# A change to a kernel

A Trainium2 kernel in raw Bass. Each change is traced through the code before it is run; then its result is given, and at the end why.

## The inputs

From the reference program:

~~~python
D_MODEL = 1024
BATCH = 1
SEQ = 512
DEPTH = 2
HEAD_DIM = 64
FOX_HEADS = 6
SB_HEADS = 6
MLA_HEADS = 4
MLA_Q_RANK = 256
MLA_KV_RANK = 128
MLA_NOPE_DIM = 64
MLA_ROPE_DIM = 32
MLA_V_DIM = 64
ROPE_THETA = 10000.0
FOX_WIDTH = FOX_HEADS * HEAD_DIM
SB_WIDTH = SB_HEADS * HEAD_DIM
MLA_WIDTH = MLA_HEADS * MLA_V_DIM
MIX_WIDTH = FOX_WIDTH + MLA_WIDTH + SB_WIDTH
Q_BLOCK = 128
IN_SPLITS = (FOX_WIDTH, FOX_WIDTH, FOX_WIDTH, FOX_HEADS,
             MLA_Q_RANK, MLA_KV_RANK, MLA_ROPE_DIM,
             SB_WIDTH, SB_WIDTH, SB_WIDTH)
IN_COLS = sum(IN_SPLITS)
PEER_HEADS = 8
PEER_N_KEYS = 128
PEER_N_EXPERTS = PEER_N_KEYS * PEER_N_KEYS
PEER_TOPK = 16
PEER_QUERY_DIM = 256
PEER_HALF = PEER_QUERY_DIM // 2
PEER_CHUNK = 128
NORM_EPS = 1e-6
kernel_name = "hybrid_fox_mla_stickbreak_peer"
_drawn_inputs = setup_inputs
def setup_inputs(seed: int = 0) -> dict:
    key = jax.random.key(seed)
    ks = jax.random.split(key, 20)
    f32 = jnp.float32
    def nrm(k, shape, scale):
        return jax.random.normal(k, shape, f32) * scale
    def gain(k, shape):
        return 1.0 + 0.02 * jax.random.normal(k, shape, f32)
    return {
        "x": nrm(ks[0], (BATCH, SEQ, D_MODEL), 1.0),
        "attn_norm_g": gain(ks[1], (DEPTH, D_MODEL)),
        "w_in": nrm(ks[2], (DEPTH, D_MODEL, IN_COLS), D_MODEL ** -0.5),
        "fgate_b": 3.0 + 0.1 * jax.random.normal(ks[3], (DEPTH, FOX_HEADS), f32),
        "mla_q_norm_g": gain(ks[4], (DEPTH, MLA_Q_RANK)),
        "w_uq": nrm(ks[5], (DEPTH, MLA_Q_RANK, MLA_HEADS * (MLA_NOPE_DIM + MLA_ROPE_DIM)), MLA_Q_RANK ** -0.5),
        "mla_kv_norm_g": gain(ks[6], (DEPTH, MLA_KV_RANK)),
        "w_ukv": nrm(ks[7], (DEPTH, MLA_KV_RANK, MLA_HEADS * (MLA_NOPE_DIM + MLA_V_DIM)), MLA_KV_RANK ** -0.5),
        "out_norm_fox": gain(ks[8], (DEPTH, FOX_WIDTH)),
        "out_norm_mla": gain(ks[9], (DEPTH, MLA_WIDTH)),
        "out_norm_sb": gain(ks[10], (DEPTH, SB_WIDTH)),
        "w_out": nrm(ks[11], (DEPTH, MIX_WIDTH, D_MODEL), MIX_WIDTH ** -0.5),
        "ffn_norm_g": gain(ks[12], (DEPTH, D_MODEL)),
        "peer_w_query": nrm(ks[13], (DEPTH, D_MODEL, PEER_HEADS * PEER_QUERY_DIM), D_MODEL ** -0.5),
        "peer_keys1": nrm(ks[14], (DEPTH, PEER_N_KEYS, PEER_HALF), PEER_HALF ** -0.5),
        "peer_keys2": nrm(ks[15], (DEPTH, PEER_N_KEYS, PEER_HALF), PEER_HALF ** -0.5),
        "peer_u": nrm(ks[16], (DEPTH, PEER_N_EXPERTS, D_MODEL), D_MODEL ** -0.5),
        "peer_v": nrm(ks[17], (DEPTH, PEER_N_EXPERTS, D_MODEL), PEER_HEADS ** -0.5),
        "final_norm_g": gain(ks[18], (D_MODEL,)),
    }
def setup_inputs(seed=0):
    import zlib
    import numpy as np
    out = dict(_drawn_inputs(seed))
    spreads = {}
    factors = {'mla_q_norm_g': 3.091,
     'out_norm_mla': 9.199,
     'final_norm_g': 24.437,
     'out_norm_fox': 7.949,
     'out_norm_sb': 7.988,
     'ffn_norm_g': 4.346}
    for name, (base, spread) in spreads.items():
        noise = np.random.default_rng([zlib.crc32(name.encode()), seed]).standard_normal(out[name].shape)
        drawn = base * np.exp(spread * noise) if base else spread * noise
        out[name] = __import__('jax').numpy.asarray(drawn.astype(out[name].dtype))
    for name, factor in factors.items():
        out[name] = (out[name] * factor).astype(out[name].dtype)
    return out
~~~

## The kernel

This version passes the check below. Parts that the changes do not touch are left out, as marked.

~~~python
from contextlib import ExitStack
import numpy as np
import concourse.bass as bass
from concourse import mybir
F32 = mybir.dt.float32
BF16 = mybir.dt.bfloat16
U32 = mybir.dt.uint32
ALU = mybir.AluOpType
ACT = mybir.ActivationFunctionType
AX = mybir.AxisListType
P = 128
D = 1024
SEQ = 512
DEPTH = 2
TILES = SEQ // P
STEPS = DEPTH * TILES
KC = D // P
HD = 64
FH, MH, SH = 6, 4, 6
# ... lines 20 to 22 left out
NOPE, ROPE = 64, 32
MD = NOPE + ROPE
EPS = 1e-6
NEG = -1e30
GONE = -3.0e38
PH = 8
NK = 128
TOPK = 16
EXPERTS = NK * NK
PICKS = PH * TOPK
C_FQ, C_FK, C_FV, C_FL = 0, FW, 2 * FW, 3 * FW
C_CQ = C_FL + FH
# ... lines 35 to 38 left out
BLOCKS = ([("in", c, WMAX) for c in (C_FQ, C_FK, C_FV, C_CQ, C_SQ, C_SK, C_SV)]
          + [("out", c, min(WMAX, D - c)) for c in range(0, D, WMAX)]
          + [("q", g * D + c, min(WMAX, D - c)) for g in range(2) for c in range(0, D, WMAX)])
NB = len(BLOCKS)
WSLOTS = 2
BLOCK_FILLS = ["fq", "fk", "fv", "cc", "sq", "sk", "sv", "wo0", "wo1", "wo2"] + [f"wq{i}" for i in range(6)]
assert NB % WSLOTS == 0
K_ID, K_MASK, K_LT, K_IOTA, K_ROPE = 0, 128, 128 + 897, 256 + 897, 272 + 897
# ... lines 47 to 52 stand in the diff
PE = G - VE
GROUPS = PICKS // G
ITS = GROUPS // 2
HEAD_POINTS = [1, 3, 5, 7, 9, 10, 11, 12, 13, 14, 15]
POINTS = (["norm", "fk", "fv", "cc", "sk", "sv", "cum", "lat", "kvup"]
          + [f"head{i}" for i in HEAD_POINTS] + ["y", "z", "wo", "ffn"]
          + ["g0a", "g0b", "g0c", "g0d", "g1a", "g1b", "g1c", "g1d"])
assert len(POINTS) == GROUPS, len(POINTS)
class Places:
    def __init__(self):
        self.p = 0
    def next(self, label):
        assert POINTS[self.p % GROUPS] == label, (POINTS[self.p % GROUPS], label)
        self.p += 1
        return (self.p - 1) % GROUPS
class Ring:
# ... lines 69 to 73 left out
    def slot(self, label):
        return self.labels.index(label) % self.bufs
# ... lines 76 to 83 left out
PA = Ring(2, [("fq", "a"), ("fk", "a"), ("fv", "a"), ("cc", "v"), ("kf", "v"), ("sq", "a"), ("sk", "a"),
# ... lines 85 to 87 left out
PB = Ring(2, [("hT0", "v"), ("hT1", "v"), ("ncT", "v"), ("cqT", "v"), ("qTm", "a"), ("kTm", "a")]
# ... lines 89 to 91 left out
DVE_LINKS = 89
ACT_LINKS = 26
def trunk(nc, x_d, w_in, fgate_b, attn_gT, lat_gT, out_gT, ffn_g, final_g, w_uq, w_ukv, w_out,
          w_q, keys_T, u_d, v_d, consts_d, out_d):
    with ExitStack() as ctx:
        def sb(name, shape, dt=F32):
            return ctx.enter_context(nc.sbuf_tensor(name, shape, dt))
        def sem(name):
            return ctx.enter_context(nc.semaphore(name))
        x_all = sb("x_all", [P, TILES, D])
# ... lines 102 to 105 left out
        h_dot = sb("h_dot", [P, D])
        kT_fox = sb("kT_fox", [P, FH // 2, SEQ])
        kT_sb = sb("kT_sb", [P, SH // 2, SEQ])
        kT_mla = sb("kT_mla", [MD, MH, SEQ])
# ... lines 110 to 112 left out
        qT_fox = sb("qT_fox", [P, FH // 2, P])
        qT_sb = sb("qT_sb", [P, SH // 2, P])
        qT_mla = sb("qT_mla", [MD, MH, P])
        ffn_gain = sb("ffn_gain", [P, DEPTH, D])
# ... lines 117 to 123 left out
        consts = sb("consts", [P, KW])
        w_ring = sb("w_ring", [P, WSLOTS, KC, WMAX])
        w_kf = sb("w_kf", [P, KC, ROPE + FH])
        mask = sb("mask", [P, SEQ + 1])
        scr = sb("scr", [P, 6, SEQ])
        c_all = sb("c_all", [P, TILES + 1, FH])
        c_cur = sb("c_cur", [P, FH])
        ncT = sb("ncT", [FH, SEQ])
        fl = sb("fl", [P, 4, FH])
        stat = sb("stat", [P, 32])
# ... lines 134 to 139 left out
        best = sb("best", [P, PH, TOPK])
        pos = sb("pos", [P, 4, TOPK], U32)
        gsum = sb("gsum", [P, 2, PH])
        ids = sb("ids", [P, 2 * PICKS], U32)
        gates = sb("gates", [P, 2 * PICKS])
        ids_f = sb("ids_f", [P, PICKS])
        layer_off = sb("layer_off", [P, DEPTH])
# ... lines 147 to 158 left out
        sc = scr[:, 0:2, :]
        pr = scr[:, 2:4, :]
        pt = scr[:, 4:6, :]
# ... lines 162 to 168 left out
        ident = consts[:, K_ID:K_ID + P]
        low_tri = consts[:, K_LT:K_LT + P]
        iota16 = consts[:, K_IOTA:K_IOTA + TOPK]
        acc = ctx.enter_context(nc.psum_tensor("acc", [P, D], F32))
        pa = ctx.enter_context(nc.psum_tensor("pa", [P, 2, SEQ], F32))
        pb = ctx.enter_context(nc.psum_tensor("pb", [P, 2, SEQ], F32))
        yp = ctx.enter_context(nc.psum_tensor("yp", [P, D], F32))
        s_load = sem("s_load")
# ... lines 177 to 180 left out
        pa_free = {e: sem(f"pa_free_{e}") for e in "av"}
        pb_free = {e: sem(f"pb_free_{e}") for e in "av"}
        py_free = {e: sem(f"py_free_{e}") for e in "av"}
        s_dve, s_act = sem("s_dve"), sem("s_act")
        s_past = {e: sem(f"s_past_{e}") for e in ("pe", "act", "dve", "pool")}
        s_ss = sem("s_ss")
        s_ln = sem("s_ln")
        s_var = sem("s_var")
        s_h = sem("s_h")
# ... lines 190 to 199 left out
        s_p = sem("s_p")
# ... lines 201 to 206 left out
        s_ids = sem("s_ids")
# ... lines 208 to 218 left out
        s_acc_free = sem("s_acc_free")
        s_fin = sem("s_fin")
        s_out = sem("s_out")
        block = ctx.enter_context(nc.Block())
        def bc(ap2, axis, count):
            return ap2.unsqueeze(axis).to_broadcast(
                [*ap2.shape[:axis], count, *ap2.shape[axis:]])
        LOADS = []
        @block.sync
        def _(sp):
            def load(dst, src):
                sp.dma_start(dst, src).then_inc(s_load, 16)
# ... lines 231 to 243 left out
            def weights(n):
                layer = n // TILES
# ... lines 246 to 264 left out
            sp.wait_ge(s_ids, STEPS)
            sp.dma_start(ffn_gain[:, 0, :], final_g.unsqueeze(0).to_broadcast([P, D])).then_inc(s_load, 16)
            for t in range(TILES):
                sp.wait_ge(s_fin, t + 1)
                sp.dma_start(out_d[0, t * P:(t + 1) * P, :], x_all[:, t, :]).then_inc(s_out, 16)
            sp.wait_ge(s_out, 16 * TILES)
        NLOADS = 16 * len(LOADS)
        @block.gpsimd
        def _(pool):
            for b in (kT_fox, kT_sb, kT_mla, v_fox, v_sb, v_mla, c_all, ncT, zero_bf):
                nc.gpsimd.memset(b[:], 0.0).then_inc(s_zero, 1)
            for l in range(DEPTH):
                nc.gpsimd.memset(layer_off[:, l:l + 1], float(l * EXPERTS)).then_inc(s_zero, 1)
            def rows_of_u(m, it, q):
                pool.wait_ge(s_dot, m * PICKS + it * R + (q + 1) * G)
                pool.sem_inc(s_past["pool"], 1)
                nc.gpsimd.tensor_copy(stage_u[:, q * G:q * G + G],
                                      ids[:, bass.ds((m % 2) * PICKS + it * R + q * G, G)]).then_inc(s_stage_u, 1)
                pool.wait_ge(s_stage_u, m * GROUPS + it * 2 + q + 1)
                pool.sem_inc(s_past["pool"], 1)
                for j in range(q * G, q * G + G):
                    pool.indirect_dma_start(
                        out=u_ring[:, j, :], out_offset=None, in_=u_d,
                        in_offset=bass.IndirectOffsetOnAxis(ap=stage_u[:, j:j + 1], axis=0)).then_inc(s_u[j], 16)
            def rows_of_v(m, it, q):
                pool.wait_ge(s_mm, (m * GROUPS + it * 2 + q + 1) * PE)
                pool.wait_ge(s_axpy, (m * GROUPS + it * 2 + q + 1) * VE)
                pool.sem_inc(s_past["pool"], 1)
                nc.gpsimd.tensor_copy(stage_v[:, q * G:q * G + G],
                                      ids[:, bass.ds((m % 2) * PICKS + it * R + q * G, G)]).then_inc(s_stage_v, 1)
                pool.wait_ge(s_stage_v, m * GROUPS + it * 2 + q + 1)
                pool.sem_inc(s_past["pool"], 1)
                for j in range(q * G, q * G + G):
                    pool.indirect_dma_start(
                        out=v_ring[:, j, :], out_offset=None, in_=v_d,
                        in_offset=bass.IndirectOffsetOnAxis(ap=stage_v[:, j:j + 1], axis=0)).then_inc(s_v[j], 16)
            with pool.Fori(0, STEPS) as m:
                pool.wait_ge(s_ids, m + 1)
                pool.sem_inc(s_past["pool"], 1)
# ... lines 304 to 312 left out
        def _(pe):
# ... lines 314 to 317 left out
            def past():
                pe.sem_inc(s_past["pe"], 1)
            def transposes(n, label, srcs, rows=P):
                fill(n, PB, "pb", pb_free, label)
                past()
                for i, s in enumerate(srcs):
                    mm = nc.tensor.transpose(pb[0:rows, PB.slot(label), i * P:(i + 1) * P], s, ident)
                return mm
            def weights(n, i):
                pe.wait_ge(s_w[i % WSLOTS], (n * (NB // WSLOTS) + i // WSLOTS + 1) * 16)
            def cols_T(n, i, label):
# ... lines 329 to 332 left out
                for j in range(w // P):
                    for c in range(KC):
                        mm = nc.tensor.matmul(pa[:, PA.slot(label), j * P:(j + 1) * P],
                                              w_ring[:, i % WSLOTS, c, j * P:(j + 1) * P], hT[:, c, :],
                                              start=(c == 0), stop=(c == KC - 1))
                mm.then_inc(pa_full, 1)
            def rows_of(n, i, label):
# ... lines 340 to 343 left out
                for c in range(KC):
                    mm = nc.tensor.matmul(pa[:, PA.slot(label), 0:w], hT[:, c, :], w_ring[:, i % WSLOTS, c, 0:w],
                                          start=(c == 0), stop=(c == KC - 1))
                mm.then_inc(pa_full, 1)
            def mixer(n):
                tile, layer = n % TILES, n // TILES
                pe.wait_ge(s_h, 4 * n + 1)
# ... lines 351 to 353 left out
                pe.wait_ge(pb_free["v"], PB.done(n, "hT1"))
# ... lines 355 to 364 left out
                for c in range(KC):
                    mm = nc.tensor.matmul(pa[:, PA.slot("kf"), 0:ROPE + FH], hT[:, c, :], w_kf[:, c, :],
                                          start=(c == 0), stop=(c == KC - 1))
                mm.then_inc(pa_full, 1)
# ... lines 369 to 381 left out
                transposes(n, "ncT", [c_cur[:]], rows=FH).then_inc(pb_full, 1)
                rows(n, "sv")
                pe.wait_ge(s_h, 4 * n + 2)
                transposes(n, "cqT", [lat[:, i * P:(i + 1) * P] for i in range(3)]).then_inc(pb_full, 1)
                rows(n, "cum")
                pe.wait_ge(pb_free["v"], PB.done(n, "cqT"))
                fill(n, PA, "pa", pa_free, "qup")
                past()
                for c in range(2):
                    mm = nc.tensor.matmul(pa[:, PA.slot("qup"), 0:MH * MD], latT[:, c, :],
                                          w_uq_sb[:, bass.ds(layer, 1), c, :].rearrange("p a n -> p (a n)"),
                                          start=(c == 0), stop=(c == 1))
                mm.then_inc(pa_full, 1)
                fill(n, PA, "pa", pa_free, "kvup")
                past()
                nc.tensor.matmul(pa[:, PA.slot("kvup"), :], latT[:, 2, :],
                                 w_ukv_sb[:, bass.ds(layer, 1), :].rearrange("p a n -> p (a n)"),
# ... lines 399 to 405 left out
                rows(n, "kvup")
                pe.wait_ge(pb_free["v"], PB.done(n, "ncT"))
                pe.wait_ge(pa_free["a"], PA.done(n, "kvup"))
                pe.wait_ge(pb_free["a"], PB.done(n, "kTm"))
            def scores(n, i):
# ... lines 411 to 437 stand in the diff
                        v = v_mla[:, b, (i - FH) * HD:(i - FH + 1) * HD]
# ... lines 439 to 445 stand in the diff
                    if i < HEADS:
                        scores(n, i)
                    if i - 1 in HEAD_POINTS:
                        rows(n, f"head{i - 1}")
                    if 1 <= i <= HEADS:
# ... lines 451 to 453 left out
            def output(n):
                rows(n, "y")
                pe.wait_ge(s_h, 4 * n + 3)
# ... lines 457 to 460 left out
                pe.wait_ge(pb_free["v"], PB.done(n, "yT1"))
# ... lines 462 to 464 left out
            def routing(n):
                layer = n // TILES
                pe.wait_ge(s_h, 4 * n + 4)
# ... lines 468 to 471 left out
                pe.wait_ge(pb_free["a"], PB.done(n, "gT1"))
                def key_scores(g):
                    pe.wait_ge(pa_free["a"], PA.done(n, f"wq{3 * g + 2}"))
                    fill(n, PY, "py", py_free, f"ks{g}")
                    past()
                    for k in range(8):
                        mm = nc.tensor.matmul(yp[:, k * NK:(k + 1) * NK], qT_peer[:, k, :],
                                              keys_sb[:, bass.ds(layer, 1), k % 2, :].rearrange("p a n -> p (a n)"),
                                              start=True, stop=True)
                    mm.then_inc(py_full, 1)
# ... lines 482 to 496 left out
                for ring, sems in ((PA, pa_free), (PB, pb_free), (PY, py_free)):
                    for e in "av":
                        pe.wait_ge(sems[e], (n + 1) * ring.per[e])
            def sum_start(m):
                pe.wait_ge(s_acc_free, m + 1)
# ... lines 502 to 505 left out
            def sum_rows(m, it, q):
                for i in range(PE):
# ... lines 508 to 510 left out
                    for c in range(2):
                        mm = nc.tensor.matmul(acc[:, c * 512:c * 512 + 512], diag[:, i, :],
                                              v_ring[:, j, c * 512:c * 512 + 512], start=False, stop=False)
                    mm.then_inc(s_mm, 1)
            def sum_end():
                for c in range(2):
                    mm = nc.tensor.matmul(acc[:, c * 512:c * 512 + 512], zero_bf[:, 0:P], zero_bf[:, :],
                                          start=False, stop=True)
                mm.then_inc(s_acc, 1)
            places = Places()
            def rows(n, label):
                if FIRST(n):
                    return
                p = places.next(label)
                if p == 1:
                    sum_start(n - 1)
                if p >= 1:
                    sum_rows(n - 1, *divmod(p - 1, 2))
# ... lines 529 to 532 left out
            pe.wait_ge(s_load, NLOADS)
            pe.wait_ge(s_zero, 9 + DEPTH)
            pe.sem_inc(s_mm, 2 * PE)
# ... lines 536 to 550 left out
        def _(act):
            links = [0]
            def link(n, ins):
                links[0] += 1
                ins.then_inc(s_act, 1)
                act.wait_ge(s_act, n * ACT_LINKS + links[0])
            def past():
                act.sem_inc(s_past["act"], 1)
            def take(n, ring, full, label):
                act.wait_ge(full, ring.full(n, label))
                past()
            def squares(src, dst, junk):
                return nc.scalar.activation(junk, src, ACT.Square, accum_out=dst)
            def rsqrt(n, k, cols, dst):
# ... lines 565 to 578 stand in the diff
                take(n, PA, pa_full, "fq")
                nc.scalar.activation(qT_fox[:].rearrange("p a n -> p (a n)"), pa[:, PA.slot("fq"), 0:FW], ACT.Copy,
                                     scale=HD ** -0.5).then_inc(pa_free["a"], 1)
                take(n, PA, pa_full, "fk")
                nc.scalar.copy(kT_fox[:, :, bass.ds(tile * P, P)],
                               pa[:, PA.slot("fk"), 0:FW].rearrange("p (a n) -> p a n", n=P)).then_inc(pa_free["a"], 1)
                rows(n, "fk")
                take(n, PA, pa_full, "fv")
                nc.scalar.copy(v_fox[:, bass.ds(tile, 1), :].rearrange("p a n -> p (a n)"),
                               pa[:, PA.slot("fv"), 0:FW]).then_inc(pa_free["a"], 1)
# ... lines 589 to 593 left out
                nc.scalar.activation(fl[:, 1, :], fl[:, 1, :], ACT.Ln, bias=1.0).then_inc(s_fl, 1)
                link(n, squares(lat[:, 0:QR], stat[:, 1:2], scr[:, 4, 0:QR]))
                squares(lat[:, QR:QR + KR], stat[:, 2:3], scr[:, 4, 256:256 + KR]).then_inc(s_ss, 1)
                rsqrt(n, 2, stat[:, 5:7], stat[:, 9:11])
                take(n, PA, pa_full, "sq")
                nc.scalar.activation(qT_sb[:].rearrange("p a n -> p (a n)"), pa[:, PA.slot("sq"), 0:SW], ACT.Copy,
                                     scale=HD ** -0.5).then_inc(pa_free["a"], 1)
                take(n, PA, pa_full, "sk")
                nc.scalar.copy(kT_sb[:, :, bass.ds(tile * P, P)],
                               pa[:, PA.slot("sk"), 0:SW].rearrange("p (a n) -> p a n", n=P)).then_inc(pa_free["a"], 1)
                rows(n, "sk")
                take(n, PA, pa_full, "sv")
                nc.scalar.copy(v_sb[:, bass.ds(tile, 1), :].rearrange("p a n -> p (a n)"),
                               pa[:, PA.slot("sv"), 0:SW]).then_inc(pa_free["a"], 1)
# ... lines 608 to 610 left out
                kv = pa[:, PA.slot("kvup"), :].rearrange("p (h d) -> p h d", d=2 * HD)
                nc.scalar.copy(k_rows[:, :, 0:NOPE], kv[:, :, 0:NOPE]).then_inc(s_knope, 1)
                nc.scalar.copy(v_mla[:, bass.ds(tile, 1), :].rearrange("p a (h d) -> p (a h) d", d=HD),
                               kv[:, :, NOPE:2 * HD]).then_inc(pa_free["a"], 1)
                rows(n, "lat")
                take(n, PB, pb_full, "qTm")
                nc.scalar.activation(qT_mla[:].rearrange("p a n -> p (a n)"), pb[0:MD, PB.slot("qTm"), :], ACT.Copy,
                                     scale=MD ** -0.5).then_inc(pb_free["a"], 1)
                take(n, PB, pb_full, "kTm")
                nc.scalar.copy(kT_mla[:, :, bass.ds(tile * P, P)],
                               pb[0:MD, PB.slot("kTm"), :].rearrange("p (a n) -> p a n", n=P)
                               ).then_inc(pb_free["a"], 1)
                rows(n, "kvup")
# ... lines 624 to 630 stand in the diff
                else:
                    link(n, nc.scalar.activation(p, s, ACT.Abs))
                    link(n, nc.scalar.activation(p, p, ACT.Exp, scale=-1.0))
                    nc.scalar.activation(p, p, ACT.Ln, bias=1.0).then_inc(s_sp, 1)
# ... lines 635 to 647 stand in the diff
                        first(n, i)
                    if 1 <= i <= HEADS:
                        second(n, i - 1)
                        turned(n, i - 1)
                    if i in HEAD_POINTS:
                        rows(n, f"head{i}")
            def output(n):
                act.wait_ge(s_y, n + 1)
                past()
                for k, (a, b) in enumerate(((0, FW), (FW, FW + MW), (FW + MW, D))):
                    link(n, squares(h[:, a:b], stat[:, 12 + k:13 + k], scr[:, 0:2, :].rearrange("p a n -> p (a n)")[:, a:b]))
                act.sem_inc(s_ss, 1)
                rsqrt(n, 3, stat[:, 16:19], stat[:, 20:23])
# ... lines 661 to 663 left out
                act.wait_ge(pa_free["v"], n * PA.per["v"] + PA.per["v"])
                past()
                squares(x_all[:, bass.ds(n % TILES, 1), :].rearrange("p a n -> p (a n)"), stat[:, 0:1],
                        scr[:, 4:6, :].rearrange("p a n -> p (a n)")).then_inc(s_ss, 1)
                rsqrt(n, 4, stat[:, 4:5], stat[:, 8:9])
                rows(n, "ffn")
            def routing(n):
                for j in range(2):
                    take(n, PB, pb_full, f"gT{j}")
                    nc.scalar.copy(hT[:, 4 * j:4 * j + 4, :].rearrange("p a n -> p (a n)"), pb[:, PB.slot(f"gT{j}"), :]
                                   ).then_inc(pb_free["a"], 1)
                def queries(i):
                    w = BLOCKS[10 + i][2]
                    take(n, PA, pa_full, f"wq{i}")
                    nc.scalar.copy(qT_peer[:, 3 * (i % 3):3 * (i % 3) + w // P, :].rearrange("p a n -> p (a n)"),
                                   pa[:, PA.slot(f"wq{i}"), 0:w]).then_inc(pa_free["a"], 1)
                def key_scores(g):
# ... lines 681 to 688 left out
                    act.sem_inc(s_keys, 1)
                    act.sem_inc(py_free["a"], 1)
# ... lines 691 to 695 left out
                key_scores(0)
                queries(3)
                rows(n, "g0c")
                queries(4)
                rows(n, "g0d")
# ... lines 701 to 710 stand in the diff
                nc.scalar.activation(gel[:, q * G:q * G + G], dots[:, q * G:q * G + G], ACT.Gelu
                                     ).then_inc(s_gel, 1)
                act.wait_ge(s_gel, k + 1 + 2)
                act.wait_ge(s_axpy, (k + 1) * VE)
                past()
                for j in range(q * G, q * G + G):
                    ins = nc.scalar.activation(coef[:, j:j + 1], gel[:, j:j + 1], ACT.Copy,
                                               scale=gates[:, bass.ds((m % 2) * PICKS + it * R + j, 1)])
                ins.then_inc(s_coef, 1)
                act.wait_ge(s_coef, k + 1)
                for i in range(PE):
                    act.wait_ge(s_mm, (k + 1) * PE + i + 1)
                    nc.scalar.activation(diag[:, i, :], ident, ACT.Copy, scale=coef[:, q * G + i:q * G + i + 1]
                                         ).then_inc(s_diag, 1)
            places = Places()
            def rows(n, label):
                if FIRST(n):
                    return
                p = places.next(label)
                if p >= 1:
                    weigh(n - 1, *divmod(p - 1, 2))
# ... lines 732 to 761 stand in the diff
            def link(n, ins):
                links[0] += 1
                ins.then_inc(s_dve, 1)
                dve.wait_ge(s_dve, n * DVE_LINKS + links[0])
            def past():
                dve.sem_inc(s_past["dve"], 1)
            def take(n, ring, full, label):
                dve.wait_ge(full, ring.full(n, label))
                past()
            def refine(n, k, var, est, dst, tmp):
                dve.wait_ge(s_ln, 4 * n + k)
                link(n, nc.vector.tensor_tensor(tmp, est, est, ALU.mult))
                link(n, nc.vector.tensor_tensor(tmp, tmp, var, ALU.mult))
                link(n, nc.vector.tensor_scalar(tmp, tmp, -0.5, 1.5, ALU.mult, ALU.add))
                link(n, nc.vector.tensor_tensor(dst, est, tmp, ALU.mult))
            def variance(dst, src, width):
# ... lines 778 to 790 stand in the diff
                        nc.vector.tensor_tensor(
                            hT[:, 4 * j:4 * j + 4, :], pb[:, PB.slot(lab), :].rearrange("p (a n) -> p a n", n=P),
                            bc(gT[:, bass.ds(layer, 1), 4 * j:4 * j + 4].rearrange("p a n -> p (a n)"), 2, P),
                            ALU.mult).then_inc(pb_free["v"], 1)
                turned(["hT0", "hT1"], gT_attn)
                rows(n, "norm")
# ... lines 797 to 799 left out
                nc.vector.tensor_copy(lat, pa[:, PA.slot("cc"), 0:QR + KR]).then_inc(pa_free["v"], 1)
                take(n, PA, pa_full, "kf")
                nc.vector.tensor_copy(q_rows[:, MH, NOPE:MD], pa[:, PA.slot("kf"), 0:ROPE])
                nc.vector.tensor_tensor(fl[:, 0, :], pa[:, PA.slot("kf"), ROPE:ROPE + FH],
                                        gate_b[:, bass.ds(layer, 1), :].rearrange("p a n -> p (a n)"),
                                        ALU.add).then_inc(pa_free["v"], 1)
                dve.wait_ge(pa_free["v"], n * PA.per["v"] + 2)
                dve.sem_inc(s_fz, 1)
# ... lines 808 to 811 left out
                dve.wait_ge(s_ss, 4 * n + 2)
                link(n, variance(stat[:, 5:6], stat[:, 1:2], QR))
                variance(stat[:, 6:7], stat[:, 2:3], KR).then_inc(s_var, 1)
                refine(n, 2, stat[:, 5:7], stat[:, 9:11], stat[:, 26:28], stat[:, 28:30])
                link(n, nc.vector.tensor_scalar(lat[:, 0:QR], lat[:, 0:QR], stat[:, 26:27], None, ALU.mult))
                nc.vector.tensor_scalar(lat[:, QR:], lat[:, QR:], stat[:, 27:28], None, ALU.mult).then_inc(s_h, 1)
# ... lines 818 to 820 left out
                nc.vector.tensor_copy(c_cur[:], pa[:, PA.slot("cum"), 0:FH]).then_inc(s_ccur, 1)
                nc.vector.tensor_copy(c_all[:, bass.ds(tile + 1, 1), :].rearrange("p a n -> p (a n)"),
                                      pa[:, PA.slot("cum"), 0:FH]).then_inc(pa_free["v"], 1)
                take(n, PB, pb_full, "ncT")
                nc.vector.tensor_scalar(ncT[:, bass.ds(tile * P, P)], pb[0:FH, PB.slot("ncT"), 0:P], -1.0, None,
                                        ALU.mult).then_inc(pb_free["v"], 1)
                take(n, PB, pb_full, "cqT")
                nc.vector.tensor_tensor(
                    latT, pb[:, PB.slot("cqT"), 0:3 * P].rearrange("p (a n) -> p a n", n=P),
                    bc(gT_lat[:, bass.ds(layer, 1), :].rearrange("p a n -> p (a n)"), 2, P),
                    ALU.mult).then_inc(pb_free["v"], 1)
                rows(n, "cum")
                take(n, PA, pa_full, "qup")
                nc.vector.tensor_copy(q_rows[:, 0:MH, :],
                                      pa[:, PA.slot("qup"), 0:MH * MD].rearrange("p (h d) -> p h d", d=MD)
                                      ).then_inc(pa_free["v"], 1)
                dve.wait_ge(pa_free["v"], n * PA.per["v"] + 4)
# ... lines 838 to 840 left out
                for k in range(2):
# ... lines 842 to 844 left out
                    link(n, nc.vector.tensor_tensor(rope_b[:, :, k, :], rot[:, :, k, :], bc(t, 1, MH + 1), ALU.mult))
                link(n, nc.vector.tensor_tensor(rot[:, :, 0, :], rope_a[:, :, 0, :], rope_b[:, :, 1, :], ALU.subtract))
                link(n, nc.vector.tensor_tensor(rot[:, :, 1, :], rope_b[:, :, 0, :], rope_a[:, :, 1, :], ALU.add))
                dve.sem_inc(s_qr, 1)
                nc.vector.tensor_copy(k_rows[:, :, NOPE:MD],
                                      q_rows[:, MH:MH + 1, NOPE:MD].to_broadcast([P, MH, ROPE])).then_inc(s_kr, 1)
                rows(n, "lat")
                dve.wait_ge(s_mask, n + 1)
                dve.wait_ge(pb_free["a"], PB.done(n, "kTm"))
                past()
                rows(n, "kvup")
            def first(n, i):
                take(n, PA, pa_full, f"s{i}")
# ... lines 858 to 878 stand in the diff
                for i in range(HEADS + 1):
                    if i < HEADS:
                        first(n, i)
                    if i >= 1:
                        second(n, i - 1)
                    if i in HEAD_POINTS:
                        rows(n, f"head{i}")
            def output(n):
                layer = n // TILES
                dve.wait_ge(s_p, (n + 1) * HEADS)
                link(n, nc.vector.reciprocal(rinv[:, 0:FH + MH], rsum[:, 0:FH + MH]))
# ... lines 890 to 896 left out
                dve.sem_inc(s_y, 1)
                dve.sem_inc(py_free["v"], 1)
                dve.wait_ge(s_ss, 4 * n + 3)
                link(n, variance(stat[:, 16:17], stat[:, 12:13], FW))
                link(n, variance(stat[:, 17:18], stat[:, 13:14], MW))
                variance(stat[:, 18:19], stat[:, 14:15], SW).then_inc(s_var, 1)
                refine(n, 3, stat[:, 16:19], stat[:, 20:23], stat[:, 23:26], stat[:, 26:29])
                for k, (a, b) in enumerate(((0, FW), (FW, FW + MW), (FW + MW, D))):
                    ins = nc.vector.tensor_scalar(h[:, a:b], h[:, a:b], stat[:, 23 + k:24 + k], None, ALU.mult)
                    if k == 2:
                        ins.then_inc(s_h, 1)
# ... lines 908 to 910 left out
                for j in range(2):
                    lab = f"yT{j}"
                    take(n, PB, pb_full, lab)
                    nc.vector.tensor_tensor(
                        hT[:, 4 * j:4 * j + 4, :], pb[:, PB.slot(lab), :].rearrange("p (a n) -> p a n", n=P),
                        bc(gT_out[:, bass.ds(layer, 1), 4 * j:4 * j + 4].rearrange("p a n -> p (a n)"), 2, P),
                        ALU.mult).then_inc(pb_free["v"], 1)
                rows(n, "z")
                for j in range(3):
# ... lines 920 to 923 left out
                    nc.vector.tensor_tensor(xs, xs, pa[:, PA.slot(f"wo{j}"), 0:w], ALU.add).then_inc(pa_free["v"], 1)
                rows(n, "wo")
                dve.wait_ge(s_ss, 4 * n + 4)
                variance(stat[:, 4:5], stat[:, 0:1], D).then_inc(s_var, 1)
                refine(n, 4, stat[:, 4:5], stat[:, 8:9], stat[:, 30:31], stat[:, 31:32])
                past()
                nc.vector.scalar_tensor_tensor(
                    out=h[:], in0=x_tile(n), scalar=stat[:, 30:31],
                    in1=ffn_gain[:, bass.ds(layer, 1), :].rearrange("p a n -> p (a n)"),
                    op0=ALU.mult, op1=ALU.mult).then_inc(s_h, 1)
# ... lines 934 to 950 left out
            def routing(n):
                layer = n // TILES
                for g in range(2):
# ... lines 954 to 960 left out
                    rows(n, "g0c" if g == 0 else "g1b")
                    pair = top[:].rearrange("p (h k) n -> p h k n", k=2)
                    for j in range(4):
                        ins = nc.vector.tensor_tensor(cand[:, j, :].rearrange("p (a b) -> p a b", b=TOPK),
                                                bc(pair[:, j, 0, :], 2, TOPK), bc(pair[:, j, 1, :], 1, TOPK), ALU.add)
                    link(n, ins)
                    bs = best[:, 4 * g:4 * g + 4, :]
                    best16(n, [cand[:, j, :] for j in range(4)], [bs[:, j, :] for j in range(4)],
                           [pos[:, j, :] for j in range(4)])
                    flat = pos[:].rearrange("p a n -> p (a n)")
# ... lines 971 to 977 stand in the diff
                                                        bc(iota16, 1, 4 * TOPK), ALU.is_equal))
                        for j in range(4):
                            hj = cand[:, j, :].rearrange("p (m i) -> p m i", i=TOPK)
                            ins = nc.vector.tensor_tensor(hj, hj, bc(top_f[:, 2 * j + k, :], 1, TOPK), ALU.mult)
                        link(n, ins)
                        link(n, nc.vector.tensor_reduce(key_f[:, k, :], hot, AX.X, ALU.add))
                    dve.sem_inc(s_keysfree, 1)
# ... lines 985 to 1005 stand in the diff
                        dve.wait_ge(s_gel, m * GROUPS + it * 2 + q + 1)
                    dve.wait_ge(s_u[j], (m * ITS + it + 1) * 16)
                    nc.vector.tensor_tensor_reduce(u_ring[:, j, :], u_ring[:, j, :], h_dot[:], 1.0, 0.0,
                                                   ALU.mult, ALU.add, dots[:, j:j + 1]).then_inc(s_dot, 1)
            def add_rows(m, it, q):
                k = m * GROUPS + it * 2 + q
                dve.wait_ge(s_coef, k + 1)
                for i in range(VE):
# ... lines 1014 to 1016 left out
                    past()
                    nc.vector.scalar_tensor_tensor(out=x_tile(m), in0=v_ring[:, j, :], scalar=coef[:, j:j + 1],
                                                   in1=x_tile(m), op0=ALU.mult, op1=ALU.add).then_inc(s_axpy, 1)
            def add_experts(m):
# ... lines 1021 to 1023 left out
                nc.vector.tensor_tensor(x_tile(m), x_tile(m), acc[:], ALU.add).then_inc(s_acc_free, 1)
            places = Places()
            def rows(n, label):
                if FIRST(n):
                    return
                p = places.next(label)
                dot_rows(n - 1, *divmod(p, 2))
                if p >= 1:
                    add_rows(n - 1, *divmod(p - 1, 2))
            dve.wait_ge(s_load, NLOADS)
            dve.wait_ge(s_zero, 9 + DEPTH)
            dve.sem_inc(s_dot, R)
            dve.sem_inc(s_gel, 2)
# ... lines 1037 to 1056 stand in the diff
            add_rows(m, 0, 0)
            with dve.Fori(1, ITS) as it:
                dot_rows(m, it, 0)
                add_rows(m, it - 1, 1)
                dot_rows(m, it, 1)
# ... lines 1062 to 1082 stand in the diff
    s = np.arange(897)[None, :] - (TILES - 1) * P
    k[:, K_MASK:K_MASK + 897] = np.where(s <= np.arange(P)[:, None], 0.0, NEG)
    k[:, K_LT:K_LT + P] = np.triu(np.ones((P, P), np.float32))
    k[:, K_IOTA:K_IOTA + TOPK] = np.arange(TOPK)
    half = ROPE // 2
    inv = (1.0 / (np.float32(10000.0) ** (np.arange(half, dtype=np.float32) / np.float32(half)))).astype(np.float32)
    ang = np.arange(SEQ, dtype=np.float32)[:, None] * inv[None, :]
    cs = np.concatenate([np.cos(ang), np.sin(ang)], axis=1).astype(np.float32)
    k[:, K_ROPE:] = cs.reshape(TILES, P, ROPE).transpose(1, 0, 2).reshape(P, TILES * ROPE)
# ... lines 1092 to 1119 left out
~~~

## The check

Each version is built for the chip and then run in the instruction-level simulator with its race detector on. The run must end, and the outputs must be finite and agree with the reference within bounds. A version can fail by a data race, a semaphore race, a deadlock, NaN or inf, wrong values, a read of memory that it has not written, or a refusal by the build. The simulator fills memory that was never written with NaN and refuses most reads of bytes that still belong to an earlier tile. The race detector takes semaphore waits and drains, with what follows from them, as order. Queue order serves between TensorE's matmuls and transposes, except in the row-tile case below; on another engine it does not order a compute instruction's write after an earlier compute instruction's read, whatever the distance. It also counts as data races, when nothing orders them, two engines on one PSUM bank and 32-partition quadrant, reads included; two matmuls from different row tiles of one tiling mode into one bank and quadrant; and two Pool instructions in which different Q7 cores both read or both write the same 16 partitions, the cores being counted from each operand's start partition. A wait on an engine's compute instruction covers its earlier compute instructions. Most reads of SBUF or PSUM bytes last written under another tensor's name are refused, padding included.

## Change 1, to the kernel above

~~~diff
--- before.py
+++ after.py
@@ -47,6 +47,8 @@
 KW = K_ROPE + TILES * 2 * (ROPE // 2)
 def FIRST(n):
     return isinstance(n, int) and n == 0
+def BLOCKS_SEEN(n):
+    return 1 if FIRST(n) else TILES
 R = 8
 G = 4
 VE = 1
@@ -411,27 +413,28 @@
                 lab = f"s{i}"
                 fill(n, PA, "pa", pa_free, lab)
                 past()
-                o = pa[:, PA.slot(lab), :]
+                w = BLOCKS_SEEN(n) * P
+                o = pa[:, PA.slot(lab), 0:w]
                 if i < FH:
                     r = slice(64 * (i % 2), 64 * (i % 2) + 64)
-                    nc.tensor.matmul(o, qT_fox[r, i // 2, :], kT_fox[r, i // 2, :], start=True, stop=False)
-                    mm = nc.tensor.matmul(o, ident[0:FH, i:i + 1].to_broadcast([FH, P]), ncT[:, :],
+                    nc.tensor.matmul(o, qT_fox[r, i // 2, :], kT_fox[r, i // 2, 0:w], start=True, stop=False)
+                    mm = nc.tensor.matmul(o, ident[0:FH, i:i + 1].to_broadcast([FH, P]), ncT[:, 0:w],
                                           start=False, stop=True)
                 elif i < FH + MH:
-                    mm = nc.tensor.matmul(o, qT_mla[:, i - FH, :], kT_mla[:, i - FH, :], start=True, stop=True)
+                    mm = nc.tensor.matmul(o, qT_mla[:, i - FH, :], kT_mla[:, i - FH, 0:w], start=True, stop=True)
                 else:
                     k = i - FH - MH
                     r = slice(64 * (k % 2), 64 * (k % 2) + 64)
-                    mm = nc.tensor.matmul(o, qT_sb[r, k // 2, :], kT_sb[r, k // 2, :], start=True, stop=True)
+                    mm = nc.tensor.matmul(o, qT_sb[r, k // 2, :], kT_sb[r, k // 2, 0:w], start=True, stop=True)
                 mm.then_inc(pa_full, 1)
             def turn(n, i):
                 pe.wait_ge(s_p, n * HEADS + i + 1)
-                transposes(n, f"p{i}", [pr[:, i % 2, b * P:(b + 1) * P] for b in range(TILES)]
+                transposes(n, f"p{i}", [pr[:, i % 2, b * P:(b + 1) * P] for b in range(BLOCKS_SEEN(n))]
                            ).then_inc(pb_full, 1)
             def pv(n, i):
                 pe.wait_ge(pb_free["a"], PB.done(n, f"p{i}"))
                 past()
-                for b in range(TILES):
+                for b in range(BLOCKS_SEEN(n)):
                     if i < FH:
                         v = v_fox[:, b, i * HD:(i + 1) * HD]
                     elif i < FH + MH:
@@ -439,7 +442,7 @@
                     else:
                         v = v_sb[:, b, (i - FH - MH) * HD:(i - FH - MH + 1) * HD]
                     mm = nc.tensor.matmul(yp[:, i * HD:(i + 1) * HD], pt[:, i % 2, b * P:(b + 1) * P], v,
-                                          start=(b == 0), stop=(b == TILES - 1))
+                                          start=(b == 0), stop=(b == BLOCKS_SEEN(n) - 1))
                 mm.then_inc(s_pv, 1)
             def attention(n):
                 for i in range(HEADS + 2):
@@ -565,14 +568,14 @@
                 act.wait_ge(s_var, 4 * n + k)
                 link(n, nc.scalar.activation(dst, cols, ACT.Ln))
                 nc.scalar.activation(dst, dst, ACT.Exp, scale=-0.5).then_inc(s_ln, 1)
-            def mixer(n):
-                tile, layer = n % TILES, n // TILES
-                if not FIRST(n):
-                    act.wait_ge(s_acc_free, n)
+            def norm_squares(n, tile):
+                if not (isinstance(n, int) and n < 2):
+                    act.wait_ge(s_acc_free, n - 1)
                     past()
                 squares(x_all[:, bass.ds(tile, 1), :].rearrange("p a n -> p (a n)"), stat[:, 0:1],
                         scr[:, 4:6, :].rearrange("p a n -> p (a n)")).then_inc(s_ss, 1)
-                rsqrt(n, 1, stat[:, 4:5], stat[:, 8:9])
+            def mixer(n):
+                tile, layer = n % TILES, n // TILES
                 past()
                 nc.scalar.copy(mask[:], consts[:, bass.ds(K_MASK + (TILES - 1 - tile) * P, SEQ + 1)]).then_inc(s_mask, 1)
                 rows(n, "norm")
@@ -624,7 +627,8 @@
             def first(n, i):
                 act.wait_ge(pa_free["v"], PA.done(n, f"s{i}"))
                 past()
-                s, p = sc[:, i % 2, :], pr[:, i % 2, :]
+                w = BLOCKS_SEEN(n) * P
+                s, p = sc[:, i % 2, 0:w], pr[:, i % 2, 0:w]
                 if i < FH + MH:
                     nc.scalar.activation(p, s, ACT.Exp, scale=-1.0, bias=nmax[:, i:i + 1],
                                          accum_out=rsum[:, i:i + 1]).then_inc(s_p, 1)
@@ -635,13 +639,15 @@
             def second(n, i):
                 if i >= FH + MH:
                     act.wait_ge(s_arg, n * SH + i - FH - MH + 1)
-                    nc.scalar.activation(pr[:, i % 2, :], pr[:, i % 2, :], ACT.Exp).then_inc(s_p, 1)
+                    p = pr[:, i % 2, 0:BLOCKS_SEEN(n) * P]
+                    nc.scalar.activation(p, p, ACT.Exp).then_inc(s_p, 1)
             def turned(n, i):
                 take(n, PB, pb_full, f"p{i}")
                 if i >= 2:
                     act.wait_ge(s_pv, n * HEADS + i - 1)
                     past()
-                nc.scalar.copy(pt[:, i % 2, :], pb[:, PB.slot(f"p{i}"), :]).then_inc(pb_free["a"], 1)
+                w = BLOCKS_SEEN(n) * P
+                nc.scalar.copy(pt[:, i % 2, 0:w], pb[:, PB.slot(f"p{i}"), 0:w]).then_inc(pb_free["a"], 1)
             def attention(n):
                 for i in range(HEADS + 1):
                     if i < HEADS:
@@ -701,10 +707,11 @@
                 queries(5)
                 rows(n, "g1a")
                 key_scores(1)
-                for p in "bcd":
-                    rows(n, f"g1{p}")
+                rows(n, "g1b")
                 act.wait_ge(s_best, n + 1)
                 nc.scalar.activation(best[:], best[:], ACT.Exp).then_inc(s_bexp, 1)
+                rows(n, "g1c")
+                rows(n, "g1d")
             def weigh(m, it, q):
                 k = m * GROUPS + it * 2 + q
                 act.wait_ge(s_dot, m * PICKS + it * R + (q + 1) * G + R)
@@ -732,30 +739,33 @@
             act.wait_ge(s_load, NLOADS)
             act.wait_ge(s_zero, 9 + DEPTH)
             def step(n):
-                links[0] = 0
                 mixer(n)
                 attention(n)
                 output(n)
                 routing(n)
+                assert links[0] == ACT_LINKS, links
+                norm_squares(n + 1, (n + 1) % TILES)
                 if not FIRST(n):
                     weigh(n - 1, *divmod(GROUPS - 1, 2))
-                assert links[0] == ACT_LINKS, links
+                links[0] = 0
+                rsqrt(n + 1, 1, stat[:, 4:5], stat[:, 8:9])
+            norm_squares(0, 0)
+            rsqrt(0, 1, stat[:, 4:5], stat[:, 8:9])
             step(0)
             with act.Fori(1, STEPS) as n:
                 step(n)
+            def final_norm(t):
+                act.wait_ge(s_acc_free, STEPS - TILES + t + 2)
+                squares(x_all[:, t, :], stat[:, 0:1], scr[:, 4:6, :].rearrange("p a n -> p (a n)")).then_inc(s_ss, 1)
+                rsqrt(STEPS, 1 + t, stat[:, 4:5], stat[:, 8:9])
+            for t in range(1, TILES - 1):
+                final_norm(t)
             act.wait_ge(s_ids, STEPS)
             act.sem_inc(s_past["act"], 1)
             with act.Fori(0, ITS) as it:
                 for q in range(2):
                     weigh(STEPS - 1, it, q)
-            act.wait_ge(s_acc_free, STEPS + 1)
-            spare = [h[:], h_dot[:]] + [scr[:, k:k + 2, :].rearrange("p a n -> p (a n)") for k in (2, 4)]
-            for t in range(TILES):
-                squares(x_all[:, t, :], stat[:, 24 + t:25 + t], spare[t]).then_inc(s_ss, 1)
-            act.wait_ge(s_var, 4 * STEPS + 1)
-            nc.scalar.activation(stat[:, 8:12], stat[:, 4:8], ACT.Ln).then_inc(s_act, 1)
-            act.wait_ge(s_act, STEPS * ACT_LINKS + 1)
-            nc.scalar.activation(stat[:, 8:12], stat[:, 8:12], ACT.Exp, scale=-0.5).then_inc(s_ln, 1)
+            final_norm(TILES - 1)
         @block.vector
         def _(dve):
             links = [0]
@@ -778,13 +788,14 @@
                 return nc.vector.tensor_scalar(dst, src, 1.0 / width, EPS, ALU.mult, ALU.add)
             def x_tile(n):
                 return x_all[:, bass.ds(n % TILES, 1), :].rearrange("p a n -> p (a n)")
-            def mixer(n):
-                tile, layer = n % TILES, n // TILES
+            def norm(n):
                 dve.wait_ge(s_ss, 4 * n + 1)
                 variance(stat[:, 4:5], stat[:, 0:1], D).then_inc(s_var, 1)
                 refine(n, 1, stat[:, 4:5], stat[:, 8:9], stat[:, 30:31], stat[:, 31:32])
                 past()
                 nc.vector.tensor_scalar(h[:], x_tile(n), stat[:, 30:31], None, ALU.mult).then_inc(s_h, 1)
+            def mixer(n):
+                tile, layer = n % TILES, n // TILES
                 def turned(labels, gT):
                     for j, lab in enumerate(labels):
                         take(n, PB, pb_full, lab)
@@ -858,21 +869,23 @@
                 if 2 <= i:
                     dve.wait_ge(s_p, n * HEADS + i - 1)
                     past()
-                s, z = sc[:, i % 2, :], pa[:, PA.slot(f"s{i}"), :]
+                w = BLOCKS_SEEN(n) * P
+                s, z = sc[:, i % 2, 0:w], pa[:, PA.slot(f"s{i}"), 0:w]
                 if i < FH + MH:
-                    nc.vector.tensor_tensor_reduce(s, z, mask[:, 0:SEQ], -1.0, -NEG, ALU.add, ALU.min,
+                    nc.vector.tensor_tensor_reduce(s, z, mask[:, 0:w], -1.0, -NEG, ALU.add, ALU.min,
                                                    nmax[:, i:i + 1]).then_inc(pa_free["v"], 1)
                 else:
-                    nc.vector.tensor_tensor(s, z, mask[:, 1:SEQ + 1], ALU.add).then_inc(pa_free["v"], 1)
+                    nc.vector.tensor_tensor(s, z, mask[:, 1:w + 1], ALU.add).then_inc(pa_free["v"], 1)
             def second(n, i):
                 k = i - FH - MH
                 if k < 0:
                     return
-                s, p = sc[:, i % 2, :], pr[:, i % 2, :]
+                w = BLOCKS_SEEN(n) * P
+                s, p = sc[:, i % 2, 0:w], pr[:, i % 2, 0:w]
                 dve.wait_ge(s_sp, n * SH + k + 1)
                 link(n, nc.vector.scalar_tensor_tensor(out=p, in0=s, scalar=0.0, in1=p, op0=ALU.max, op1=ALU.add))
-                back = pr[:, i % 2, ::-1]
-                link(n, nc.vector.tensor_tensor_scan(back, consts[:, K_LT + P - 1:K_LT + P].to_broadcast([P, SEQ]),
+                back = p[:, ::-1]
+                link(n, nc.vector.tensor_tensor_scan(back, consts[:, K_LT + P - 1:K_LT + P].to_broadcast([P, w]),
                                                      back, 0.0, ALU.mult, ALU.add))
                 nc.vector.tensor_tensor(p, s, p, ALU.subtract).then_inc(s_arg, 1)
             def attention(n):
@@ -971,7 +984,8 @@
                     nc.vector.tensor_scalar(pos_h[:, 0, :], flat, 4, None, ALU.logical_shift_right)
                     link(n, nc.vector.tensor_scalar(pos_h[:, 1, :], flat, TOPK - 1, None, ALU.bitwise_and))
                     link(n, nc.vector.tensor_copy(pos_f, pos_h))
-                    rows(n, "g0d" if g == 0 else "g1c")
+                    if g == 0:
+                        rows(n, "g0d")
                     for k in range(2):
                         hot = cand[:].rearrange("p a n -> p (a n)").rearrange("p (m i) -> p m i", i=TOPK)
                         link(n, nc.vector.tensor_tensor(hot, bc(pos_f[:, k, :], 2, TOPK),
@@ -985,21 +999,20 @@
                     link(n, nc.vector.scalar_tensor_tensor(out=ids_f[:, 64 * g:64 * g + 64], in0=key_f[:, 0, :],
                                                            scalar=float(NK), in1=key_f[:, 1, :],
                                                            op0=ALU.mult, op1=ALU.add))
+                past()
+                nc.vector.tensor_scalar(ids[:, bass.ds((n % 2) * PICKS, PICKS)], ids_f[:],
+                                        layer_off[:, bass.ds(layer, 1)], None, ALU.add).then_inc(s_ids, 1)
                 link(n, nc.vector.tensor_copy(gsum[:, 0, :], best[:, :, 0]))
                 nc.vector.tensor_tensor(best[:], best[:], bc(gsum[:, 0, :], 2, TOPK), ALU.subtract).then_inc(s_best, 1)
                 dve.wait_ge(s_bexp, n + 1)
                 link(n, nc.vector.tensor_reduce(gsum[:, 0, :], best[:], AX.X, ALU.add))
                 link(n, nc.vector.reciprocal(gsum[:, 1, :], gsum[:, 0, :]))
             def hand_over(n):
-                layer = n // TILES
-                half = bass.ds((n % 2) * PICKS, PICKS)
+                link(n, nc.vector.tensor_tensor(
+                    gates[:, bass.ds((n % 2) * PICKS, PICKS)].rearrange("p (h n) -> p h n", n=TOPK), best[:],
+                    bc(gsum[:, 1, :], 2, TOPK), ALU.mult))
                 dve.wait_ge(s_dot, n * PICKS + R)
-                past()
-                nc.vector.tensor_scalar(ids[:, half], ids_f[:], layer_off[:, bass.ds(layer, 1)], None, ALU.add)
                 nc.vector.tensor_copy(h_dot[:], h[:])
-                link(n, nc.vector.tensor_tensor(gates[:, half].rearrange("p (h n) -> p h n", n=TOPK), best[:],
-                                                bc(gsum[:, 1, :], 2, TOPK), ALU.mult))
-                dve.sem_inc(s_ids, 1)
             def dot_rows(m, it, q):
                 for j in range(q * G, q * G + G):
                     if j % G == 0:
@@ -1037,20 +1050,34 @@
             dve.sem_inc(s_axpy, 2 * VE)
             dve.sem_inc(s_acc_free, 1)
             def step(n):
-                links[0] = 0
                 mixer(n)
                 attention(n)
                 output(n)
                 routing(n)
+                rows(n, "g1c")
                 rows(n, "g1d")
                 hand_over(n)
+                assert links[0] == DVE_LINKS, links
                 if not FIRST(n):
                     add_rows(n - 1, *divmod(GROUPS - 1, 2))
+                links[0] = 0
+                norm(n + 1)
+                if not FIRST(n):
                     add_experts(n - 1)
-                assert links[0] == DVE_LINKS, links
+            norm(0)
             step(0)
             with dve.Fori(1, STEPS) as n:
                 step(n)
+            def final_norm(t):
+                dve.wait_ge(s_ss, 4 * STEPS + 1 + t)
+                variance(stat[:, 4:5], stat[:, 0:1], D).then_inc(s_var, 1)
+                refine(STEPS, 1 + t, stat[:, 4:5], stat[:, 8:9], stat[:, 30:31], stat[:, 31:32])
+                nc.vector.scalar_tensor_tensor(out=x_all[:, t, :], in0=x_all[:, t, :], scalar=stat[:, 30:31],
+                                               in1=ffn_gain[:, 0, :], op0=ALU.mult, op1=ALU.mult).then_inc(s_fin, 1)
+            dve.wait_ge(s_load, NLOADS + 16)
+            nc.vector.tensor_tensor(x_all[:, 0, :], h[:], ffn_gain[:, 0, :], ALU.mult).then_inc(s_fin, 1)
+            for t in range(1, TILES - 1):
+                final_norm(t)
             m = STEPS - 1
             dot_rows(m, 0, 0)
             dot_rows(m, 0, 1)
@@ -1062,21 +1089,7 @@
                 add_rows(m, it, 0)
             add_rows(m, ITS - 1, 1)
             add_experts(m)
-            base = STEPS * DVE_LINKS
-            dve.wait_ge(s_ss, 4 * STEPS + TILES)
-            variance(stat[:, 4:8], stat[:, 24:28], D).then_inc(s_var, 1)
-            dve.wait_ge(s_ln, 4 * STEPS + 1)
-            v, e, t, r = stat[:, 4:8], stat[:, 8:12], stat[:, 12:16], stat[:, 16:20]
-            for k, f in enumerate((lambda: nc.vector.tensor_tensor(t, e, e, ALU.mult),
-                                   lambda: nc.vector.tensor_tensor(t, t, v, ALU.mult),
-                                   lambda: nc.vector.tensor_scalar(t, t, -0.5, 1.5, ALU.mult, ALU.add),
-                                   lambda: nc.vector.tensor_tensor(r, e, t, ALU.mult))):
-                f().then_inc(s_dve, 1)
-                dve.wait_ge(s_dve, base + k + 1)
-            dve.wait_ge(s_load, NLOADS + 16)
-            for k in range(TILES):
-                nc.vector.scalar_tensor_tensor(out=x_all[:, k, :], in0=x_all[:, k, :], scalar=stat[:, 16 + k:17 + k],
-                                               in1=ffn_gain[:, 0, :], op0=ALU.mult, op1=ALU.mult).then_inc(s_fin, 1)
+            final_norm(TILES - 1)
 def shape_constants():
     k = np.zeros((P, KW), np.float32)
     k[:, K_ID:K_ID + P] = np.eye(P, dtype=np.float32)
~~~

### Trace

1. Hunks in order.
 - `BLOCKS_SEEN`: 1 block in step 0, 4 otherwise.
 - PE `scores`, `turn`, `pv`: the width of the `pa` operands in `scores`, the number of blocks into `pb` and `yp` in `turn` and `pv`.
 - ACT `norm_squares`: wait and squares leave `mixer`.
 - ACT `first`, `second`, `turned`: width `w`.
 - ACT routing: the `best` exp moves ahead of g1c.
 - ACT `step` and tail: `norm_squares(n + 1)`, `rsqrt(n + 1)`, `final_norm`, `links`.
 - DVE `norm` split off; `first` and `second` narrowed.
 - DVE routing: g1c moves out, the `ids` write and `s_ids` move earlier, `hand_over` shrinks.
 - DVE `step` and tail: `norm(n + 1)` before `add_experts(n - 1)`; tile 0 from `h`; `final_norm(t)`.

2. Are all narrowed bytes of step 0 written before they are read? `w` = 128. Scores write `pa` columns 0:128, DVE reads 0:128 and writes `sc` 0:128, and ACT writes `pr` 0:128. One transpose fills `pb` 0:128, `turned` copies 0:128 and `pv` uses b = 0 with start and stop both true. The mask slice `1:w + 1` lies in 513 columns. From step 1 the width is 512 and each part is rewritten at full width; `kT_*`, `v_*` and `ncT` were zeroed by Pool. `p[:, ::-1]` reverses 128 columns, matching the `[P, w]` broadcast. This closes.

3. Do the link counts hold? ACT: `rsqrt(0, 1, ...)` leaves links = 1, `step(0)` must reach 26, then `links[0] = 0` and `rsqrt(1)` waits for 26 + 1. DVE: `norm(0)` leaves 4, the step reaches 89, then reset, then `norm(1)` waits for 89 + 1 to 89 + 4. The old code asserted 89 both with FIRST (no `add_experts`) and without, so `add_rows` and `add_experts` hold no links. In the tail links start at 4 (DVE) and 1 (ACT) over base STEPS, which agrees with the increments done.

4. Do `s_ss`, `s_var`, `s_ln` and `s_h` agree? Each step adds four, with the next step's first one now added early: 4(n+1)+1 for `norm(n + 1)`. After step 7 each of `s_ss`, `s_var`, `s_ln` is 33. `final_norm(1)` reaches 34, t = 2 reaches 35, t = 3 reaches 36, equal to `4 * STEPS + 1 + t`.

5. Is `x_all` finished when it is squared? `s_acc_free` starts at 1 and is m + 2 after `add_experts(m)`. `norm_squares(n + 1)` waits for n, thus m = n - 2; tile (n+1)%4 needs only m = n - 3. The tail waits for 6 + t, thus m = 4 + t, the exact last update of tile t. For n = 1 the wait is for 1, already there.

6. Can the new order lock? Group 28 is weighed at g1b on ACT, and DVE's `add_rows` of 28 at its g1b needs that `s_coef`. DVE then raises `s_best`, ACT does the exp, and DVE goes on with dots of 30, needing `s_gel` through 28. Dots of 31 need gel of 29, made at ACT's g1c, which needs only dots of 29. At the end ACT squares before `weigh` of 31; DVE adds that group, then `norm` waits for `s_ss`; ACT's `rsqrt` waits for `s_var`. No cycle appears in the printed lines.

7. Early `s_ids`: could `ids` be overwritten while Pool still copies it? The half `n % 2` last served step n - 2, whose final axpy DVE ended in step n - 1; the line waiting for its v rows is left out, and that order is unchanged by the move. `final_g` goes into `ffn_gain[:, 0, :]` after `s_ids` 8, while step 7 uses index 1. `gates` is written and linked before dots of n, which ACT waits for through `s_dot`.

8. Is `h` safe in the loop? `hand_over` reads `h` into `h_dot`; then `norm(n + 1)` runs four links before writing `h`, and a wait covers earlier instructions. PE read the old `h` for gT before the key scores DVE consumed. The next reader is PE, through `s_h` 4(n+1)+1. `mask` is rewritten after ACT's `rsqrt` waited on `s_var`, later than DVE's mask reads. These close.

9. Now the last trip, n = 7. `norm(8)` ends with `nc.vector.tensor_scalar(h[:], x_tile(n), ...).then_inc(s_h, 1)`. `x_tile(8)` is `x_all[:, 0, :]`, so this instruction reads tile 0 and writes `h`. Next on DVE comes `add_experts(6)`, on tile 2, then `dve.wait_ge(s_load, NLOADS + 16)`, then `nc.vector.tensor_tensor(x_all[:, 0, :], h[:], ffn_gain[:, 0, :], ALU.mult)`. This reads `h` and overwrites tile 0. Which wait covers that `tensor_scalar`?
 - `s_h` is waited on by PE in `mixer`, but there is no mixer 8, and DVE does not wait on it here.
 - The last `refine` link precedes the `tensor_scalar`.
 - The `s_load` wait follows SP's DMA, which follows `s_ids` 8, raised in `routing(7)`, before `norm(8)`.
 - `add_experts` has three unprinted lines, but they are unchanged, and in the old order it ran before the next step's norm. Its waits were met without `norm(n + 1)`, so they cannot depend on it.
 - The increment on `add_experts` is not awaited by DVE before the write.

10. Does queue order help? The detector does not take DVE queue order for a write after an earlier read, whatever the distance. Tile 0 read by `norm(8)` and written by the final multiply is such a pair. `h` is likewise read after a same-engine write with no wait; the Trainium skill's Vector page says the DRAIN does not make that safe, though one intervening operation removed the effect in its measurement. The loop's exit stands between the two; no printed line shows a drain there, and the skill treats a branch as sequencer work only.

11. The other tail accesses: `final_norm(t)` updates tile t in place in one instruction, after `s_ss`; the read of `stat[:, 30:31]` by one is separated from the next write by links. ACT's junk in `scr[:, 4:6, :]` is separated by its own `rsqrt` link. Nothing further.

12. Weighing: numbers, counts and progress look right, so values and hangs are less likely. The one uncovered place is tile 0's finish, an unordered write after a read on `x_all[:, 0, :]`, together with `h`, certain on every schedule unless the loop's end orders it. The forecast is a data race.

Verdict before the run: it fails with a data race (chance of passing: 30 in 100).

### Result

The version failed with a data race.

~~~text
RaceCondition: Single-core race (core 0)
READ(h) without proper synchronization with prior op WRITE(h) which is DVE instruction #4180, but this READ is only synchronized with DVE instructions through #4179.
Prior Instruction I-7594 : DVE TensorScalarPtr out=[dt.float32@h_set:[[1024, 128], [1, 1024]]] in=[dt.float32@x_all_set:R[DVE_tmp_7601][[4096, 128], [1, 1024]], dt.float32@stat_set+30:[[32, 128], [1, 1]]] op0=AluOpType.mult reverse0=False op1=AluOpType.bypass reverse1=False apply_transpose=False is_tensor_scalar_addr=False is_scalar_tensor_tensor=False is_tensor_tensor_scan=False negate_second_output=False  update:S[s_h]++1
Current Instruction I-7614 : DVE TensorTensor wait:S[s_load]>=176 out=[dt.float32@x_all_set:[[4096, 128], [1, 1024]]] in=[dt.float32@h_set:[[1024, 128], [1, 1024]], dt.float32@ffn_gain_set:[[2048, 128], [1, 1024]]] op=AluOpType.mult  update:S[s_fin]++1
~~~

## Trying a fix

Step 9 found it: I-7594, DVE #4180, is the `tensor_scalar` of `norm(8)` writing `h`; I-7614, tile 0's multiply, reads it knowing DVE only through #4179. A DVE wait for that write's `s_h` increment, the 33rd, must precede the multiply and also orders tile 0's overwrite.

~~~diff
--- before.py
+++ after.py
@@ -1075,4 +1075,5 @@
                 nc.vector.scalar_tensor_tensor(out=x_all[:, t, :], in0=x_all[:, t, :], scalar=stat[:, 30:31],
                                                in1=ffn_gain[:, 0, :], op0=ALU.mult, op1=ALU.mult).then_inc(s_fin, 1)
+            dve.wait_ge(s_h, 4 * STEPS + 1)
             dve.wait_ge(s_load, NLOADS + 16)
             nc.vector.tensor_tensor(x_all[:, 0, :], h[:], ffn_gain[:, 0, :], ALU.mult).then_inc(s_fin, 1)
~~~

Four `s_h` increments per step and the early one of `norm(8)` make 33, so the wait is met only once `h` is written and tile 0 has been read, and nothing raises `s_h` later. A wrong count would deadlock, but PE's waits use the same numbering. The remaining risk is a second fault in the tail that the first hid; `final_norm` appears ordered by `s_ss`, `s_ln` and the links. Chance of passing: 88 in 100.

The patched version passed the check.

The run confirms that the wait orders the write of `h` and the read of tile 0 before the multiply; it was not run on a chip. It cures the fault for the check and gives up no part of the change. Two wordings go too far. "must precede": awaiting the `s_acc_free` increment of `add_experts(6)` would, by the code, also cover the write. "A wrong count would deadlock": only one too high would.

## Why change 1 failed

The check's rule decides: waits and drains order, DVE queue order does not cover a read after a write. Before the change `h` from `norm` went to PE through `s_h`, and the tail never read `h`.

The Trainium skill's Vector page calls an unwaited same-engine read after write unsafe, but one intervening DVE op removed the stale read. `add_experts(6)` stands between, so only the checker objects (not run).

On a chip. Only the checker objects to this; by the code and the pages no harm to the result on a chip follows (not run).

The trace in hindsight. Step 9 decided it. Step 8's "The next reader is PE" fails for `norm(8)`, whose next reader of `h` is DVE's tail multiply; step 9 puts that right. Steps 10 and 12 put the tile 0 write after read first, with `h` beside it; the message names the read of `h`. The open doubt whether the loop's end orders the pair is settled: it does not. The patched version covers the tile 0 pair by the same wait. Steps 7, 8 and 9 leaned on left-out lines, step 8 for PE's reads of `h` for gT, step 9 by arguing that the unprinted `add_experts` waits are unchanged.

To carry over. When a loop is software-pipelined so that its last trip runs the next step's head, check who reads that result after the loop: for this check a consumer on the producing engine, TensorE apart, needs a wait or a drain between the two that covers the producer.
